# A change to a kernel

A Trainium2 kernel in Tile for eight cores. Each change is traced through the code before it is run; then its result is given, and at the end why.

## The inputs

From the reference program:

~~~python
D_MODEL = 1024
BATCH = 1
SEQ = 256
DEPTH = 1
DEC_BATCH = 1
DEC_SEQ = 1024
PAST_LEN = 128
H_RET = 4
DK_RET = 128
DV_RET = 128
RET_CHUNK = 128
H_HG = 4
DK_HG = 128
DV_HG = 128
HG_CHUNK = 64
N_EXPERTS = 16
CAPACITY_FACTOR = 2
D_EXPERT = 2048
ROPE_BASE = 10000.0
NORM_EPS = 1e-6
RET_QK = H_RET * DK_RET
RET_V = H_RET * DV_RET
HG_K = H_HG * DK_HG
HG_V = H_HG * DV_HG
COL_SIZES = [RET_QK, RET_QK, RET_V, RET_V, HG_K, HG_V, HG_K, HG_K, HG_V, D_MODEL, D_MODEL]
D_IN = int(sum(COL_SIZES))
kernel_name = "hybrid_bidir_retention_hgrn2_ec_moe"
_drawn_inputs = setup_float32
def setup_float32(seed: int = 0) -> dict:
    key = jax.random.key(0)
    ks = jax.random.split(key, 24)
    nrm = lambda k, shape, scale: jax.random.normal(k, shape, jnp.float32) * scale
    gain = lambda k, shape: 1.0 + 0.01 * jax.random.normal(k, shape, jnp.float32)
    L, D = DEPTH, D_MODEL
    return {
        "x_prompt": nrm(ks[0], (BATCH, SEQ, D), 1.0),
        "x_sample": nrm(ks[1], (DEC_BATCH, DEC_SEQ, D), 1.0),
        "c_prompt": nrm(ks[2], (BATCH, D), 1.0),
        "c_sample": nrm(ks[3], (DEC_BATCH, D), 1.0),
        "w_ada": nrm(ks[4], (L, D, 6 * D), 0.5 * D ** -0.5),
        "b_ada": nrm(ks[5], (L, 6 * D), 0.01),
        "g_pre1": gain(ks[6], (L, D)),
        "g_post1": gain(ks[7], (L, D)),
        "w_in": nrm(ks[8], (L, D, D_IN), D ** -0.5),
        "gn_ret": gain(ks[9], (L, RET_V)),
        "gn_hg": gain(ks[10], (L, HG_V)),
        "lb_logits": nrm(ks[11], (L + 1, HG_K), 0.5),
        "w_br_ret": nrm(ks[12], (L, RET_V, D), RET_V ** -0.5),
        "w_br_hg": nrm(ks[13], (L, HG_V, D), HG_V ** -0.5),
        "w_out": nrm(ks[14], (L, D, D), D ** -0.5),
        "g_pre2": gain(ks[15], (L, D)),
        "g_post2": gain(ks[16], (L, D)),
        "w_router": nrm(ks[17], (L, D, N_EXPERTS), D ** -0.5),
        "w_gate": nrm(ks[18], (L, N_EXPERTS, D, D_EXPERT), D ** -0.5),
        "w_up": nrm(ks[19], (L, N_EXPERTS, D, D_EXPERT), D ** -0.5),
        "w_down": nrm(ks[20], (L, N_EXPERTS, D_EXPERT, D), D_EXPERT ** -0.5),
    }
def setup_float32(seed=0):
    import zlib
    import numpy as np
    out = dict(_drawn_inputs(seed))
    spreads = {}
    factors = {'g_pre1': 2.843,
     'g_post1': 3.163,
     'gn_ret': 6.272,
     'gn_hg': 5.029,
     'g_pre2': 2.682,
     'g_post2': 8.0}
    for name, (base, spread) in spreads.items():
        noise = np.random.default_rng([zlib.crc32(name.encode()), seed]).standard_normal(out[name].shape)
        drawn = base * np.exp(spread * noise) if base else spread * noise
        out[name] = __import__('jax').numpy.asarray(drawn.astype(out[name].dtype))
    for name, factor in factors.items():
        out[name] = (out[name] * factor).astype(out[name].dtype)
    return out
def setup_inputs():
    return {k: jnp.asarray(v).astype(jnp.bfloat16) for k, v in setup_float32(0).items()}
~~~

## The kernel

This version passes the check below. Parts that the changes do not touch are left out, as marked.

~~~python
import numpy as np
from concourse import mybir, bass, tile
from concourse.kernels.custom_comms.mesh import tile_mesh_reducescatter_device
from concourse.kernels.custom_comms.operand import DstId, remote_transfer
from concourse.libnrt import (
    TRN2_NUM_CORES_PER_NODE,
    PhysicalAddress,
    get_dma_mask_from_physical,
    logical_to_physical_core_id,
)
F32 = mybir.dt.float32
BF = mybir.dt.bfloat16
F16 = mybir.dt.float16
I32 = mybir.dt.int32
I16 = mybir.dt.int16
A = mybir.AluOpType
AF = mybir.ActivationFunctionType
G8 = [list(range(8))]
EPS = 1e-6
NT = 1680
def input_shard_spec():
    e8 = (None, ("core_a", "core_b", "hbm"), None, None)
    return {
        "x_prompt": (None, "hbm", None),
        "x_sample": (None, "hbm", None),
        "w_gate": e8,
        "w_up": e8,
        "w_down": e8,
    }
def _tables():
    tab = np.zeros((8, 128, NT), np.float32)
    inv = 1.0 / (np.float32(10000.0) ** (np.arange(64, dtype=np.float32) / np.float32(64)))
    for pid in range(8):
# ... lines 34 to 37 left out
        T = tab[pid]
# ... lines 39 to 49 left out
        for n in range(4):
            T[:, 1665 + n] = np.exp(lg * 128 * (n if t else 3 - n))
        T[:, 1672] = np.exp(lg * (127 - i)) * sc
        T[:, 1673] = np.exp(lg * i) * sc
        T[:, 1674] = np.exp(lg * 128)
        T[:, 1675] = 1.0 if t else -1.0
        T[:, 1676] = -T[:, 1675]
    p = np.arange(128)
# ... lines 58 to 67 left out
    for g in range(8):
        R = 2 * (g % 4) + g // 4
# ... lines 70 to 85 left out
def kernel(tc, ins, outs):
# ... lines 87 to 95 left out
    V, S, PE, PO, SP = nc.vector, nc.scalar, nc.tensor, nc.gpsimd, nc.sync
    es = ExitStack()
    def ag(dst, src, pat):
        with tc.collective(replica_groups=G8, shared_outs=[dst], sems=1) as cc:
            inc = cc.remote_dma_broadcast_einops(dst, src, remote_sem=cc.sems[0], repeat=pat)
            cc.wait_inc(cc.sems[0], inc, acquire=[dst])
    def pair(dst, src):
        with tc.collective(replica_groups=G8, shared_outs=[dst], sems=2) as cc:
            passed = cc.remote_sem_update_broadcast(cc.sems[1]).ins
            for arm in tc.SwitchCoreId([mybir.EngineType.Pool], n=4 * TRN2_NUM_CORES_PER_NODE):
                _p2p(cc, arm, arm.logical ^ 1, [(src, dst, 8)])
            cc.wait_inc(cc.sems[0], 8, acquire=[dst])
            cc.wait_inc(cc.sems[1], passed.remote_sem_inc(), acquire=[dst])
    with es:
        per = es.enter_context(tc.tile_pool(name="per", bufs=1))
        ps = es.enter_context(tc.tile_pool(name="ps", bufs=1, space=bass.MemoryType.PSUM))
        w1s, mes, zes = ExitStack(), ExitStack(), ExitStack()
        w1 = w1s.enter_context(tc.tile_pool(name="w1", bufs=1, side="right"))
        wzp = zes.enter_context(tc.tile_pool(name="wzp", bufs=1, side="right"))
        fr = mes.enter_context(tc.tile_pool(name="fr", bufs=1))
        def pst(tag, bufs, shape=(128, 512), dt=F32):
            return ps.tile(list(shape), dt, name=tag, tag=tag, bufs=bufs)
        def psS(shape=(128, 512), dt=F32):
            return pst("s", 3, shape, dt)
        def psP(shape=(128, 512), dt=F32):
            return pst("p", 2, shape, dt)
        def mt(nme, shape=(128, 640), dt=F32, tag=None, bufs=1):
            return fr.tile(list(shape), dt, name=nme, tag=tag or nme, bufs=bufs)
        vr = mt("vr", (100, 128), BF)
        rows = [("c_prompt", 0, 8), ("c_sample", 8, 8), ("g_pre1", 16, 8), ("g_post1", 24, 8),
                ("g_pre2", 32, 8), ("g_post2", 40, 8), ("b_ada", 48, 48)]
        for n, (nm, r, c) in enumerate(rows):
            (SP, S)[n % 2].dma_start(out=vr[r:r + c, :], in_=ins[nm][:, :].rearrange("a (r p) -> (a r) p", p=128))
        S.dma_start(out=vr[96:97, :], in_=ins["gn_ret"][:, bass.ds(h * 128, 128)])
        SP.dma_start(out=vr[97:98, :], in_=ins["gn_hg"][:, bass.ds(h * 128, 128)])
        S.dma_start(out=vr[98:100, :], in_=ins["lb_logits"][:, bass.ds(h * 128, 128)])
        cst = per.tile([128, 514], F32, name="cst")
        PO.dma_start(out=cst[:], in_=cstd[:, :])
        IDF, ONF = cst[:, 0:128], cst[:, 128:256]
        xt = mt("xt", (128, 5, 1024), BF)
# ... lines 136 to 147 left out
        def lw(*nms):
            for nme in nms:
                SP.dma_start(out=wh[:, :, slot[nme], :], in_=wiv[:, :, bass.ds(h * 128 + gcol[nme], 128)])
        lw("ff")
        wz = wzp.tile([128, 8, 2048], BF, name="wz")
        wbr = w1.tile([128, 2, 4, 1024], BF, name="wbr")
        wo = w1.tile([128, 8, 1024], BF, name="wo")
        wr = per.tile([128, 8, 16], BF, name="wr")
        IDB = per.tile([128, 128], BF, name="IDB")
        V.tensor_copy(out=IDB[:], in_=IDF)
        IDH = per.tile([128, 128], F16, name="IDH")
        V.tensor_copy(out=IDH[:], in_=IDF)
        ONB = per.tile([128, 128], BF, name="ONB")
        V.tensor_copy(out=ONB[:], in_=ONF)
        eps = per.tile([128, 1], F32, name="eps")
# ... lines 163 to 165 left out
        vc = per.tile([128, 100], F32, name="vc")
        V.tensor_copy(out=vc[:], in_=pv[:])
# ... lines 168 to 170 left out
        V.tensor_scalar(out=cs[:], in0=cs[:], scalar1=0.5, scalar2=0.5, op0=A.mult, op1=A.add)
        V.tensor_tensor(out=cs[:], in0=cs[:], in1=vc[:, 0:16], op=A.mult)
        ch = mt("ch", (128, 8, 4), F16)
        csv = cs[:].rearrange("p (s k) -> p k s", s=2)
        V.tensor_copy(out=ch[:, :, 0:2], in_=csv)
        V.tensor_tensor(out=ch[:, :, 2:4], in0=csv, in1=ch[:, :, 0:2], op=A.subtract)
        lb = per.tile([128, 4], F32, name="lb")
        V.tensor_tensor(out=lb[:, 3:4], in0=vc[:, 98:99], in1=vc[:, 99:100], op=A.subtract)
        S.activation(out=lb[:, 0:1], in_=lb[:, 3:4], func=AF.Tanh, scale=0.5)
        V.tensor_scalar(out=lb[:, 1:2], in0=lb[:, 0:1], scalar1=-0.25, scalar2=0.25, op0=A.mult, op1=A.add)
        V.tensor_scalar(out=lb[:, 2:3], in0=lb[:, 0:1], scalar1=0.25, scalar2=-0.25, op0=A.mult, op1=A.add)
        V.tensor_scalar(out=lb[:, 3:4], in0=lb[:, 0:1], scalar1=0.25, scalar2=0.75, op0=A.mult, op1=A.add)
        FSC, NFSC, FBI = lb[:, 1:2], lb[:, 2:3], lb[:, 3:4]
        gq = per.tile([128, 2], F32, name="gq")
        V.tensor_scalar(out=gq[:], in0=vc[:, 96:98], scalar1=0.25, scalar2=None, op0=A.mult)
        mods = per.tile([128, 48, 2], F32, name="mods")
        def late_loads(pay):
            dep = pay[0:1, 0, 0:1]
            def ld(out, in_, corner):
                V.tensor_copy(out=corner, in_=dep)
                SP.dma_start(out=out, in_=in_)
            def lwd(*nms):
                for nme in nms:
                    ld(wh[:, :, slot[nme], :], wiv[:, :, bass.ds(h * 128 + gcol[nme], 128)], wh[0:1, 0, slot[nme], 0:1])
# ... lines 195 to 223 left out
        s1 = per.tile([128, 8, 2], F32, name="s1")
        b82 = lambda x: x.unsqueeze(2).to_broadcast([128, 8, 2])
        V.scalar_tensor_tensor(out=s1[:], in0=mods[:, 8:16, :], scalar=1.0, in1=b82(gpre1), op0=A.add, op1=A.mult)
        sh1 = mods[:, 0:8, :]
# ... lines 228 to 230 left out
        for j in range(5):
            if j % 2:
                V.scalar_tensor_tensor(out=jk2[:], in0=xt[:, j, :], scalar=1.0, in1=xt[:, j, :], op0=A.mult, op1=A.mult, accum_out=ss[:, j:j + 1])
            else:
                S.activation(out=jk[:], in_=xt[:, j, :], func=AF.Square, accum_out=ss[:, j:j + 1])
        def rstd_small(dst, src, scale, n):
            S.activation(out=dst, in_=src, func=AF.Sqrt, scale=scale, bias=eps[0:n, :])
            V.reciprocal(out=dst, in_=dst)
# ... lines 239 to 241 left out
        V.tensor_copy(out=rsh[:], in_=rs[:])
        rshf = mt("rshf", (128, 5))
        V.tensor_copy(out=rshf[:], in_=rsh[:])
        rsl = mt("rsl", (128, 5))
        V.tensor_tensor(out=rsl[:], in0=rs[:], in1=rshf[:], op=A.subtract)
        DG = mt("DG", (128, 5, 2, 128), F16, tag="PB")
# ... lines 248 to 262 left out
        V.tensor_copy(out=hT[:, :, 0:128], in_=h32[:])
        V.tensor_tensor(out=hl[:], in0=h32[:], in1=hT[:, :, 0:128], op=A.subtract)
        for k in range(8):
# ... lines 266 to 269 left out
            if k % 2 == 0:
                S.activation(out=hT[:, k, 128:640], in_=pq[:], func=AF.Identity, scale=s1[:, k, 1:2], bias=sh1[:, k, 1:2])
            else:
                V.tensor_scalar(out=hT[:, k, 128:640], in0=pq[:], scalar1=s1[:, k, 1:2], scalar2=sh1[:, k, 1:2], op0=A.mult, op1=A.add)
        ho = w1.tile([128, 8, 160], F16, name="ho")
        hol = w1.tile([128, 8, 32], F16, name="hol")
        V.tensor_copy(out=ho[:, :, 0:32], in_=hT[:, :, bass.ds(h * 32, 32)])
        V.tensor_copy(out=ho[:, :, 32:160], in_=hT[:, :, bass.ds(h * 128 + 128, 128)])
        V.tensor_copy(out=hol[:], in_=hl[:, :, bass.ds(h * 32, 32)])
        sz = w1.tile([128, 8, 2, 128], F16, name="sz")
        szp = w1.tile([128, 8, 2, 32], F32, name="szp")
# ... lines 281 to 293 left out
        def proj(nme):
            a, b = psS(), psP((128, 128))
            i = slot[nme]
            for k in range(8):
                w = wh[:, k, i, :]
                PE.matmul(a[:], w, hT[:, k, 128:640], start=(k == 0), stop=(k == 7))
                PE.matmul(b[:], w, hT[:, k, 0:128], start=(k == 0), stop=False)
                PE.matmul(b[:], w, hl[:, k, :], start=False, stop=(k == 7))
            return a, b
        def rot(nme, tag):
            a, b = proj(nme)
            r = mt("r" + nme, tag=tag)
            sw = mt("sw" + nme, tag="sw")
            for (o, src) in ((0, b), (128, a)):
                n = src.shape[-1]
                S.activation(out=sw[0:64, o:o + n], in_=src[64:128, :], func=AF.Copy)
                S.activation(out=sw[64:128, o:o + n], in_=src[0:64, :], func=AF.Copy)
                V.tensor_tensor(out=r[:, o:o + n], in0=src[:], in1=tab[:, o:o + n], op=A.mult)
            PO.tensor_tensor(out=sw[:], in0=sw[:], in1=tab[:, 640:1280], op=A.mult)
            V.tensor_tensor(out=r[:], in0=r[:], in1=sw[:], op=A.add)
            return r
        PP = mt("PP", (128, 2, 641))
        V.memset(PP[:, :, 0:1], 0.0)
        K1, sig, SG = {}, {}, {}
        for nme, sl in (("ff", 1), ("fb", 0)):
# ... lines 319 to 322 left out
            kx = mt("k" + nme)
            PO.tensor_scalar(out=kx[:], in0=sg[:], scalar1=NFSC, scalar2=FSC, op0=A.mult, op1=A.add)
            K1[sl], sig[sl] = kx, sg
        for nme in ("gr", "gh"):
# ... lines 327 to 340 left out
        VT = mt("VT", (128, 2, 5, 256), tag="wa")
# ... lines 342 to 344 left out
        for j in range(5):
            pn = psS((128, 256))
            for k in range(8):
                w2 = wh[:, k, 1:3, :].rearrange("p a c -> p (a c)")
                PE.matmul(pn[:], hT[:, k, j * 128:j * 128 + 128], w2, start=(k == 0), stop=(k == 7 and j > 0))
                if j == 0:
                    PE.matmul(pn[:], hl[:, k, :], w2, start=False, stop=(k == 7))
            S.activation(out=Vc[:, j, :], in_=pn[:, 0:128], func=AF.Copy, accum_out=vm[:, j:j + 1])
            V.tensor_copy(out=In[:, j, :], in_=pn[:, 128:256])
        V.tensor_scalar(out=vm[:], in0=vm[:], scalar1=1.0 / 128, scalar2=None, op0=A.mult)
        V.tensor_tensor(out=Vc[:], in0=Vc[:], in1=vm[:].unsqueeze(2).to_broadcast([128, 5, 128]), op=A.subtract)
        V.tensor_scalar(out=Vf[:, :, 0:128], in0=Vc[:], scalar1=tab[:, 1672:1673], scalar2=None, op0=A.mult)
        V.tensor_scalar(out=Vf[:, :, 128:256], in0=Vc[:], scalar1=tab[:, 1673:1674], scalar2=None, op0=A.mult)
# ... lines 358 to 361 left out
        KH, QE = {}, {}
        for sl in (1, 0):
# ... lines 364 to 369 left out
            dk = mt(f"dk{sl}")
            sgn = 1.0 if sl == 1 else -1.0
            if sl == 1:
                V.tensor_scalar(out=dk[:], in0=d[:], scalar1=-75.0, scalar2=None, op0=A.max)
                V.tensor_scalar(out=d[:], in0=d[:], scalar1=75.0, scalar2=None, op0=A.min)
            else:
                V.tensor_scalar(out=dk[:], in0=d[:], scalar1=75.0, scalar2=None, op0=A.min)
                V.tensor_scalar(out=d[:], in0=d[:], scalar1=-75.0, scalar2=None, op0=A.max)
            S.activation(out=dk[:], in_=dk[:], func=AF.Exp, scale=-sgn)
            S.activation(out=d[:], in_=d[:], func=AF.Exp, scale=sgn)
            PO.tensor_tensor(out=dk[:], in0=dk[:], in1=K1[sl][:], op=A.mult)
            KH[sl], QE[sl] = dk, d
        mid2 = PP[:, :, 32:640:64]
        V.tensor_tensor(out=e1[:], in0=mid2, in1=PP[:, :, 0:640:64], op=A.subtract)
        V.tensor_tensor(out=e2[:], in0=PP[:, :, 64:641:64], in1=mid2, op=A.subtract)
        V.tensor_tensor(out=gg[:], in0=PP[:, :, 96:640:64], in1=PP[:, :, 32:576:64], op=A.subtract)
# ... lines 386 to 392 left out
        E = mt("E", (128, 2, 4, 128))
        KN = mt("KN", (128, 5, 128))
# ... lines 395 to 405 left out
        V.tensor_copy(out=E[:, :, 0, :], in_=TB[:, 0, :].rearrange("p (a b) -> p a b", a=2))
        V.tensor_copy(out=Rf[:, 2, :], in_=TB[:, 1, 0:128])
        for j in (2, 3, 4):
            o = Rf[:, j + 1, :] if j < 4 else E[:, 0, 1, :]
            V.scalar_tensor_tensor(out=o, in0=Rf[:, j, :], scalar=gC, in1=TB[:, j, 0:128], op0=A.mult, op1=A.add)
        V.tensor_copy(out=Rb[:, 3, :], in_=TB[:, 4, 128:256])
        for j in (3, 2, 1):
            o = Rb[:, j - 1, :] if j > 1 else E[:, 1, 1, :]
            V.scalar_tensor_tensor(out=o, in0=Rb[:, j, :], scalar=gC, in1=TB[:, j, 128:256], op0=A.mult, op1=A.add)
        SS = mt("SS", (128, 2, 10, 128), tag="xt")
        kn = {}
        for sl in (1, 0):
            kn[sl] = mt(f"kn{sl}", (128, 5, 128))
            for j in range(5):
                pk = psP((128, 128))
                PE.transpose(pk[:], KH[sl][:, j * 128:j * 128 + 128], IDF)
                if j % 2:
                    V.tensor_copy(out=kn[sl][:, j, :], in_=pk[:])
                else:
                    S.activation(out=kn[sl][:, j, :], in_=pk[:], func=AF.Copy)
        TP = [psP((128, 2, 128)) for _ in range(2)]
        TS = {1: [pst("ys", 2, (128, 4, 128)) for _ in range(2)], 0: [psS((128, 4, 128)) for _ in range(2)]}
        tmat = lambda sl, c: TP[c][:, sl, :] if c < 2 else TS[sl][c % 2][:, c // 2 - 1, :]
        for c in range(10):
            r = slice(64 * (c % 2), 64 * (c % 2) + 64)
            for sl in (1, 0):
                c_ = c if sl == 1 else (1 - c if c < 2 else 11 - c)
                r = slice(64 * (c_ % 2), 64 * (c_ % 2) + 64)
                PE.matmul(tmat(sl, c_), kn[sl][r, c_ // 2, :], In[r, c_ // 2, :], start=True, stop=True)
# ... lines 435 to 437 left out
        for seg, cc_ in (("p", [0, 1]), ("s", list(range(2, 10)))):
            for n in range(len(cc_)):
                for sl in (1, 0):
                    c = cc_[n] if sl == 1 else cc_[-1 - n]
                    pk = tmat(sl, c)
                    U = mt(f"U{sl}", (128, 128), tag=f"U{sl}", bufs=2)
                    if n == 0:
                        V.tensor_copy(out=U[:], in_=pk)
                    else:
                        pc, pU = st8[sl]
                        gi = min(c, pc)
# ... lines 449 to 451 left out
                    if n == len(cc_) - 1:
                        ee = (e2 if sl == 1 else e1)[:, sl, c:c + 1]
                        V.tensor_scalar(out=E[:, 1 - sl, 2 + (seg == "s"), :], in0=U[:], scalar1=ee, scalar2=None, op0=A.mult)
        snd = mt("snd", (128, 512), tag="kn0")
        V.tensor_copy(out=snd[:], in_=E[:, bass.ds(t, 1), :, :].rearrange("p a b c -> p (a b c)"))
# ... lines 457 to 460 left out
        QBF = mt("QBF", (128, 2, 640), tag="wa")
        QC = mt("QC", tag="KN")
        t5 = lambda o: tab[:, o:o + 128].unsqueeze(1).to_broadcast([128, 5, 128])
        v5 = lambda x: x.rearrange("p (a b) -> p a b", a=5)
        V.tensor_tensor(out=v5(QBF[:, 1, :]), in0=v5(qr[:]), in1=t5(1408), op=A.mult)
        V.tensor_tensor(out=v5(QBF[:, 0, :]), in0=v5(qr[:]), in1=t5(1536), op=A.mult)
        V.tensor_tensor(out=v5(QC[:]), in0=v5(QBF[:, bass.ds(t, 1), :].rearrange("p a b -> p (a b)")),
                        in1=tab[:, 1664:1669].unsqueeze(2).to_broadcast([128, 5, 128]), op=A.mult)
        QCH = mt("QCH", tag="kn1")
        PPf = PP[:].rearrange("p a b -> p (a b)")
        rf = mt("rf", (128, 2))
        V.tensor_copy(out=rf[:, 0:1], in_=PPf[:, bass.ds(t * 513 + 128, 1)])
        V.tensor_copy(out=rf[:, 1:2], in_=PPf[:, bass.ds(t * 129 + 640, 1)])
        V.tensor_scalar(out=rf[:], in0=rf[:], scalar1=tab[:, 1676:1677], scalar2=None, op0=A.mult)
        V.tensor_copy(out=QCH[:], in_=PPf[:, bass.ds(t * 642, 640)])
# ... lines 476 to 479 left out
        V.tensor_tensor(out=QCH[:], in0=QCH[:], in1=qh[:], op=A.mult)
        PT = mt("PT", (128, 5, 128), tag="sw")
        pp = psS()
        pp0 = psP((128, 128))
        for j in range(5):
            o = pp0[:] if j == 0 else pp[:, (j - 1) * 128:j * 128]
            PE.matmul(o, kr[:, j * 128:j * 128 + 128], qr[:, j * 128:j * 128 + 128], start=True, stop=True)
        V.tensor_tensor(out=PT[:, 0, :], in0=pp0[:], in1=tab[:, 1280:1408], op=A.mult)
        V.tensor_tensor(out=PT[:, 1:5, :], in0=pp[:].rearrange("p (a b) -> p a b", a=4),
                        in1=tab[:, 1280:1408].unsqueeze(1).to_broadcast([128, 4, 128]), op=A.mult)
# ... lines 490 to 494 left out
        for sl, po in ((1, pf), (0, pb)):
            for c in range(10):
# ... lines 497 to 499 left out
                if sl == 1:
                    PE.matmul(po[b0:b0 + 64, n, 32:64], kh[:, c0:c0 + 64], qe[:, hi], start=True, stop=True)
                    PE.matmul(po[b0:b0 + 32, n, 0:32], kh[:, lo], qe[:, lo], start=True, stop=True)
                    PE.matmul(po[b0 + 32:b0 + 64, n, 0:32], kh[:, hi], zz[:], start=True, stop=True)
                else:
                    PE.matmul(po[b0:b0 + 64, n, 0:32], kh[:, c0:c0 + 64], qe[:, lo], start=True, stop=True)
                    PE.matmul(po[b0 + 32:b0 + 64, n, 32:64], kh[:, hi], qe[:, hi], start=True, stop=True)
                    PE.matmul(po[b0:b0 + 32, n, 32:64], kh[:, lo], zz[:], start=True, stop=True)
        PB = mt("PB", (128, 5, 128))
        V.memset(PB[:], 0.0)
        mb = lambda o: cst[:, o:o + 64].unsqueeze(1).to_broadcast([128, 5, 64])
        V.tensor_tensor(out=PH2[:], in0=pb[:], in1=mb(320), op=A.mult)
        for b0 in (0, 64):
# ... lines 513 to 517 left out
        yp = pst("yp", 1, (128, 256))
        yro = lambda j: yp[:, 0:128] if j == 0 else yrs[:, (j - 1) * 128:j * 128]
        yho = lambda j: yp[:, 128:256] if j == 0 else yhs[:, (j - 1) * 128:j * 128]
        for j in range(5):
            o, qs = yro(j), slice(j * 128, j * 128 + 128)
# ... lines 523 to 525 left out
            if 1 <= j <= 3:
                PE.matmul(o, Rb[:, j, :], QBF[:, 0, qs], start=False, stop=False)
            PE.matmul(o, Sin[:, 0 if j == 0 else 1, :], QC[:, qs], start=False, stop=True)
        for n in range(5):
            o = yho(n)
            PE.matmul(o, In[:, n, :], PB[:, n, :], start=True, stop=False)
            for c in (2 * n, 2 * n + 1):
# ... lines 533 to 536 left out
                if c not in (1, 9):
                    PE.matmul(oc, SS[:, 0, c, :], QE[0][:, qs], start=False, stop=False)
            PE.matmul(o, Sin[:, 2 if n == 0 else 3, :], QCH[:, n * 128:n * 128 + 128], start=False, stop=True)
        yb = mt("yb", (128, 8, 384), F16, tag="wh")
        PO.memset(yb[:], 0.0)
        ybv = yb[:].rearrange("p (h t) f -> p t h f", t=2)[:, bass.ds(t, 1), :, :].rearrange("p a h f -> p (a h) f")
        RT = mt("RT", (128, 10))
# ... lines 544 to 553 left out
            V.scalar_tensor_tensor(out=sg[:, 0:128], in0=sg[:, 0:128], scalar=gq[:, m:m + 1], in1=yp[:, po:po + 128], op0=A.mult, op1=A.mult)
            V.scalar_tensor_tensor(out=sg[:, 128:640], in0=sg[:, 128:640], scalar=gq[:, m:m + 1], in1=ys[:], op0=A.mult, op1=A.mult)
        for m, nme in enumerate(("gr", "gh")):
            pr = psS()
            pr0 = psP((128, 128))
            for j in range(5):
                o = pr0[:] if j == 0 else pr[:, (j - 1) * 128:j * 128]
                PE.matmul(o, RT[:, 5 * m + j:5 * m + j + 1].to_broadcast([128, 128]), IDF, start=True, stop=True)
            sg = SG[nme]
            h4 = lambda x: x.rearrange("p (h f) -> p h f", h=4)
            V.tensor_tensor(out=sg[:, 0:128], in0=sg[:, 0:128], in1=pr0[:], op=A.mult)
            yhi = mt(f"yhi{m}", (128, 128), F16)
            V.tensor_copy(out=yhi[:], in_=sg[:, 0:128])
            V.tensor_copy(out=ybv[:, :, m * 160:m * 160 + 32], in_=h4(yhi[:]))
            V.tensor_tensor(out=ybv[:, :, 320 + m * 32:352 + m * 32], in0=h4(sg[:, 0:128]), in1=h4(yhi[:]), op=A.subtract)
            V.tensor_tensor(out=ybv[:, :, m * 160 + 32:m * 160 + 160], in0=h4(sg[:, 128:640]), in1=h4(pr[:]), op=A.mult)
        zes.close()
        yrp = w1s.enter_context(tc.tile_pool(name="yrp", bufs=1, side="right"))
        yr = yrp.tile([128, 8, 384], F16, name="yr")
        with tc.collective(replica_groups=G8, shared_outs=[yr[:]], sems=1) as cc:
            inc = cc.remote_dma_broadcast_einops(yr[:], yb[:], remote_sem=cc.sems[0], rearrange="R p S f -> S p R f")
            cc.wait_inc(cc.sems[0], inc, acquire=[yr[:]])
        mes.close()
        ma = es.enter_context(tc.tile_pool(name="ma", bufs=1))
        x1n = ma.tile([128, 2, 1024], F32, name="x1n")
        gp2n = ma.tile([128, 2, 1024], F16, name="gp2n")
        chunks = {}
        def load_chunk(pool, tag, e, kind, q, dep=None):
            tl = pool.tile([128, 4096], BF, name=f"{kind}{e}{q}", tag=tag, bufs=1)
            if dep is not None:
                V.tensor_copy(out=tl[0:1, 0:1], in_=dep)
            if kind == "d":
                v = tl[:].rearrange("p (k c) -> p k c", k=4)
                src = ins["w_down"][0, e].rearrange("(k p) c -> p k c", p=128)[:, q * 4:q * 4 + 4, :]
            else:
                v = tl[:].rearrange("p (k c) -> p k c", k=8)
                src = ins["w_gate" if kind == "g" else "w_up"][0, e].rearrange("(k p) c -> p k c", p=128)[:, :, q * 512:q * 512 + 512]
            SP.dma_start(out=v, in_=src)
            chunks[(e, kind, q)] = v
        rp = es.enter_context(tc.tile_pool(name="rp", bufs=1))
        bes = ExitStack()
        bp = bes.enter_context(tc.tile_pool(name="bp", bufs=1, side="right"))
        xo = bp.tile([128, 2, 1024], BF, name="xo")
        S.dma_start(out=xo[:, 0, :], in_=ins["x_sample"][0, bass.ds(h * 128, 128), :])
        S.dma_start(out=xo[0:32, 1, :], in_=ins["x_prompt"][0, bass.ds(h * 32, 32), :])
        x1 = bp.tile([128, 8, 160], F32, name="x1")
        pxs = psP((128, 8, 128), BF)
        pxp = psP((128, 8, 32), BF)
        for k in range(8):
            PE.transpose(pxs[:, k, :], xo[:, 0, k * 128:k * 128 + 128], IDB[:])
            PE.transpose(pxp[:, k, :], xo[0:32, 1, k * 128:k * 128 + 128], IDB[0:32, 0:32])
        V.tensor_copy(out=x1[:, :, 32:160], in_=pxs[:])
        V.tensor_copy(out=x1[:, :, 0:32], in_=pxp[:])
        gp1 = bp.tile([128, 8, 2], F32, name="gp1")
        V.tensor_tensor(out=gp1[:], in0=mods[:, 16:24, :], in1=b82(gpost1), op=A.mult)
        s2 = bp.tile([128, 8, 2], F32, name="s2")
        V.scalar_tensor_tensor(out=s2[:], in0=mods[:, 32:40, :], scalar=1.0, in1=b82(gpre2), op0=A.add, op1=A.mult)
        gv = bp.tile([128, 3, 8, 2], F16, name="gv")
        V.tensor_tensor(out=gv[:, 0], in0=mods[:, 40:48, :], in1=b82(gpost2), op=A.mult)
        V.tensor_copy(out=gv[:, 1], in_=mods[:, 24:32, :])
        V.tensor_tensor(out=gv[:, 2], in0=mods[:, 24:32, :], in1=gv[:, 1], op=A.subtract)
        sh2n = bp.tile([128, 2, 1024], F16, name="sh2n")
        for i, dst in ((0, gp2n), (1, sh2n)):
            for s_ in range(2):
                for k2 in range(2):
                    px = psS()
                    for k4 in range(4):
                        PE.matmul(px[:, k4 * 128:k4 * 128 + 128], gv[:, i, k2 * 4 + k4, s_:s_ + 1].to_broadcast([128, 128]), IDH[:], start=True, stop=True)
                    S.activation(out=dst[:, 1 - s_, k2 * 512:k2 * 512 + 512], in_=px[:], func=AF.Copy)
        shw = bp.tile([128, 2, 16], F32, name="shw")
        for s_ in range(2):
            px = psP((128, 16))
            for k in range(8):
                for i in (1, 2):
                    PE.matmul(px[:], gv[:, i, k, s_:s_ + 1].to_broadcast([128, 128]), wr[:, k, :], start=(k == 0 and i == 1), stop=(k == 7 and i == 2))
            V.tensor_copy(out=shw[:, s_, :], in_=px[:])
        yo = bp.tile([128, 4, 384], F16, name="yo")
        V.tensor_copy(out=yo[:], in_=yr[:].rearrange("p (h t) f -> p t h f", t=2)[:, bass.ds(t, 1), :, :].rearrange("p a h f -> p (a h) f"))
        for q in range(4):
            load_chunk(ma, f"c{2 * q}", 0, "g", q, yo[0:1, 0, 0:1])
            load_chunk(ma, f"c{2 * q + 1}", 0, "u", q, yo[0:1, 0, 0:1])
        mg = bp.tile([128, 8, 160], F16, name="mg")
        mgl = bp.tile([128, 8, 32], F16, name="mgl")
        mp = bp.tile([128, 8, 32], F32, name="mp")
        for m in range(8):
            pbk = psS((128, 2, 160))
            for br in range(2):
                for k in range(4):
                    w = wbr[:, br, k, m * 128:m * 128 + 128]
                    if k == 3:
                        PE.matmul(pbk[:, br, 0:32], w, yo[:, k, 320 + br * 32:352 + br * 32], start=False, stop=False)
                    PE.matmul(pbk[:, br, :], w, yo[:, k, br * 160:br * 160 + 160], start=(k == 0), stop=(k == 3))
                    if k < 3:
                        PE.matmul(pbk[:, br, 0:32], w, yo[:, k, 320 + br * 32:352 + br * 32], start=False, stop=False)
            gm = bp.tile([128, 2, 160], F32, name="gm", tag="gm", bufs=2)
            V.scalar_tensor_tensor(out=gm[:, :, 32:160], in0=sz[:, m], scalar=1.0, in1=pbk[:, :, 32:160], op0=A.add, op1=A.mult)
            V.scalar_tensor_tensor(out=gm[:, :, 0:32], in0=szp[:, m], scalar=1.0, in1=pbk[:, :, 0:32], op0=A.add, op1=A.mult)
            V.tensor_tensor(out=mg[:, m, :], in0=gm[:, 0, :], in1=gm[:, 1, :], op=A.add)
            V.tensor_tensor(out=mp[:, m, :], in0=gm[:, 0, 0:32], in1=gm[:, 1, 0:32], op=A.add)
            V.tensor_tensor(out=mgl[:, m, :], in0=mp[:, m, :], in1=mg[:, m, 0:32], op=A.subtract)
        zs = bp.tile([128, 8, 160], F32, name="zs")
        sq = bp.tile([128, 8, 160], BF, name="sq")
        pms = psP((128, 160))
        SEG = ((0, slice(0, 32)), (1, slice(32, 160)))
        for m in range(8):
            pz = psS((128, 160))
            for k in range(8):
                w = wo[:, k, m * 128:m * 128 + 128]
                if k == 7:
                    PE.matmul(pz[:, 0:32], w, mgl[:, k, :], start=False, stop=False)
                PE.matmul(pz[:], w, mg[:, k, :], start=(k == 0), stop=(k == 7))
                if k < 7:
                    PE.matmul(pz[:, 0:32], w, mgl[:, k, :], start=False, stop=False)
            S.activation(out=sq[:, m, :], in_=pz[:], func=AF.Square)
            for s_, c_ in SEG:
                V.tensor_scalar(out=zs[:, m, c_], in0=pz[:, c_], scalar1=gp1[:, m, s_:s_ + 1], scalar2=None, op0=A.mult)
            if m > 0:
                PE.matmul(pms[:], ONB[:], sq[:, m - 1, :], start=(m == 1), stop=False)
        PE.matmul(pms[:], ONB[:], sq[:, 7, :], start=False, stop=True)
        r1 = bp.tile([128, 160], F32, name="r1")
        S.activation(out=r1[:], in_=pms[:], func=AF.Sqrt, scale=1.0 / 1024, bias=eps[:])
        V.reciprocal(out=r1[:], in_=r1[:])
        x1h = bp.tile([128, 8, 160], F16, name="x1h")
        x1l = bp.tile([128, 8, 160], F16, name="x1l")
        pss, psp = psP((128, 1)), psP((32, 1))
        for k4 in range(4):
            kk = slice(2 * k4, 2 * k4 + 2)
            V.tensor_tensor(out=zs[:, kk, :], in0=zs[:, kk, :], in1=r1[:].unsqueeze(1).to_broadcast([128, 2, 160]), op=A.mult)
            V.tensor_tensor(out=x1[:, kk, :], in0=x1[:, kk, :], in1=zs[:, kk, :], op=A.add)
            S.activation(out=sq[:, kk, :], in_=x1[:, kk, :], func=AF.Square)
            for s_, c_ in SEG:
                n = c_.stop - c_.start
                V.tensor_tensor(out=zs[:, kk, c_], in0=x1[:, kk, c_], in1=s2[:, kk, s_:s_ + 1].to_broadcast([128, 2, n]), op=A.mult)
            S.activation(out=x1h[:, kk, :], in_=zs[:, kk, :], func=AF.Copy)
            V.tensor_tensor(out=x1l[:, kk, :], in0=zs[:, kk, :], in1=x1h[:, kk, :], op=A.subtract)
        af = per.tile([128, 2, 16], F32, name="af")
        V.memset(af[:], 0.0)
        h2n = bp.tile([128, 2, 1056], I16, name="h2n")
        sm = bp.tile([128, 2, 4], F32, name="sm")
        for i, (s_, c_) in enumerate(SEG[::-1]):
            n = c_.stop - c_.start
            pss = psP((128, 17))
            for k in range(8):
                PE.matmul(pss[0:n, 0:1], sq[:, k, c_], ONB[:, 0:1], start=(k == 0), stop=(k == 7))
            for k in range(8):
                PE.matmul(pss[0:n, 1:17], x1h[:, k, c_], wr[:, k, :], start=(k == 0), stop=False)
                PE.matmul(pss[0:n, 1:17], x1l[:, k, c_], wr[:, k, :], start=False, stop=(k == 7))
            r2, mxl, sme = (sm[0:n, i, q:q + 1] for q in range(3))
            S.activation(out=r2, in_=pss[0:n, 0:1], func=AF.Sqrt, scale=1.0 / 1024, bias=eps[0:n, :])
            V.reciprocal(out=r2, in_=r2)
            lg = bp.tile([128, 16], F32, name=f"lg{i}")
            V.scalar_tensor_tensor(out=lg[0:n, :], in0=pss[0:n, 1:17], scalar=r2, in1=shw[0:n, s_, :], op0=A.mult, op1=A.add)
            V.tensor_reduce(out=mxl, in_=lg[0:n, :], axis=mybir.AxisListType.X, op=A.max)
            V.tensor_scalar(out=mxl, in0=mxl, scalar1=-1.0, scalar2=None, op0=A.mult)
            S.activation(out=af[0:n, i, :], in_=lg[0:n, :], func=AF.Exp, bias=mxl, accum_out=sme)
            V.reciprocal(out=sme, in_=sme)
            V.tensor_scalar(out=af[0:n, i, :], in0=af[0:n, i, :], scalar1=sme, scalar2=None, op0=A.mult)
        afa = per.tile([128, 8, 32], F32, name="afa")
        ag(afa[:], af[:].rearrange("p a b -> p (a b)"), "R p f -> S p R f")
        hall = nc.dram_tensor("hall", [1024, 1056], I16)
        halp = nc.dram_tensor("halp", [256, 1056], I16)
# ... lines 715 to 725 left out
        ams = rp.tile([128, 8, 2], F32, name="ams")
        amp = rp.tile([128, 2, 2], F32, name="amp")
# ... lines 728 to 732 left out
        rid = rp.tile([128, 1280], F16, name="rid")
        S.dma_start(out=rid[:], in_=ridd[:, :].to_broadcast([128, 1280]))
        IOT, IOT32 = cst[:, 512:513], cst[:, 513:514]
        TRI = cst[:, 384:512]
        PTs = [rp.tile([128, 1024], BF, name=f"PTs{j}") for j in range(2)]
        PTp = rp.tile([64, 256], BF, name="PTp")
        idx = rp.tile([128, 2, 3], F32, name="idx")
        idi = rp.tile([128, 2, 2], I32, name="idi")
        gat = rp.tile([128, 2, 2], F32, name="gat")
        xe = []
        def rank(j):
            row = rp.tile([128, 1280], F32, name="row", tag="row", bufs=1)
# ... lines 745 to 755 left out
            def cmps(N, g, aj, o, outs_):
                cmp = rp.tile([128, 1024], BF, name="cmp", tag="cmp", bufs=2)
                eqt = rp.tile([128, 128], BF, name="eqt", tag="eqt", bufs=2)
# ... lines 759 to 776 left out
            jkk = rp.tile([128, 512], F32, name="jkk", tag="jkk", bufs=1)
            V.scalar_tensor_tensor(out=jkk[0:32, 0:256], in0=rkp[0:32, :], scalar=IOT[0:32, :], in1=rid[0:32, 1024:1280], op0=A.is_equal, op1=A.mult, accum_out=idx[0:32, j, 2:3])
            V.tensor_copy(out=idi[0:32, j, 1:2], in_=idx[0:32, j, 2:3])
            for g in range(8):
                yield from cmps(1024, g, ams[:, g, j:j + 1], 0, [rk0, rk1])
            yield
            for q, rk in ((0, rk0), (1, rk1)):
                V.scalar_tensor_tensor(out=jkk[:], in0=rk[:], scalar=IOT, in1=rid[:, q * 512:q * 512 + 512], op0=A.is_equal, op1=A.mult, accum_out=idx[:, j, q:q + 1])
            V.tensor_tensor(out=idi[:, j, 0:1], in0=idx[:, j, 0:1], in1=idx[:, j, 1:2], op=A.add)
            yield
            xg = rp.tile([128, 1056], I16, name=f"xg{j}", tag="xg", bufs=1)
            xgp = rp.tile([32, 1056], I16, name=f"xgp{j}", tag="xgp", bufs=1)
            PO.indirect_dma_start(xgp[:], None, halp[:, :], bass.IndirectOffsetOnAxis(ap=idi[0:32, j, 1:2], axis=0))
            PO.indirect_dma_start(xg[:], None, hall[:, :], bass.IndirectOffsetOnAxis(ap=idi[:, j, 0:1], axis=0))
            V.tensor_scalar(out=PTs[j][:, 0:512], in0=rk0[:], scalar1=IOT, scalar2=None, op0=A.is_equal)
            V.tensor_scalar(out=PTs[j][:, 512:1024], in0=rk1[:], scalar1=IOT, scalar2=None, op0=A.is_equal)
            V.tensor_scalar(out=PTp[pj, :], in0=rkp[pj, :], scalar1=IOT32[pj, :], scalar2=None, op0=A.is_equal)
            yield "gathered"
            px = psS((128, 8, 128), BF)
            pq = psP((128, 8, 32), BF)
            for k in range(8):
                PE.transpose(pq[:, k, :], xgp[:, k * 128:k * 128 + 128].bitcast(BF), IDB[0:32, 0:32])
            for k in range(8):
                PE.transpose(px[:, k, :], xg[:, k * 128:k * 128 + 128].bitcast(BF), IDB[:])
            xe_ = rp.tile([128, 8, 160], BF, name=f"xe{j}")
            V.tensor_copy(out=xe_[:, :, 128:160], in_=pq[:])
            V.tensor_copy(out=xe_[:, :, 0:128], in_=px[:])
            V.tensor_copy(out=gat[:, j, 0:1], in_=xg[:, 1024:1056].bitcast(F32)[:, bass.ds(pid * 2 + j, 1)])
            V.tensor_copy(out=gat[pj, j, 1:2], in_=xgp[:, 1024:1056].bitcast(F32)[:, bass.ds(pid * 2 + j, 1)])
            xe.append(xe_)
            xgs.append(xg)
        xgs = []
        for _ in rank(0):
            pass
        xg0 = xgs[0]
        for k2 in range(2):
            px, pq = psP(), psP()
            for k4 in range(4):
                k = k2 * 4 + k4
                PE.transpose(px[:, k4 * 128:k4 * 128 + 128], x1[:, k, 32:160], IDF)
                PE.transpose(pq[0:32, k4 * 128:k4 * 128 + 128], x1[:, k, 0:32], IDF)
            S.activation(out=x1n[:, 0, k2 * 512:k2 * 512 + 512], in_=px[:], func=AF.Copy)
            S.activation(out=x1n[0:32, 1, k2 * 512:k2 * 512 + 512], in_=pq[0:32, :], func=AF.Copy)
        bes.close()
        w1s.close()
        mo = es.enter_context(tc.tile_pool(name="mo", bufs=1, side="right"))
        for q in range(4):
            load_chunk(mo, f"r{q}", 0, "d", q, xg0[0:1, 0:1].bitcast(BF))
        for q in range(2):
            load_chunk(mo, f"r{4 + 2 * q}", 1, "g", q, xg0[0:1, 0:1].bitcast(BF))
            load_chunk(mo, f"r{5 + 2 * q}", 1, "u", q, xg0[0:1, 0:1].bitcast(BF))
        for q in range(2, 4):
            load_chunk(ma, f"c{2 * q - 4}", 1, "g", q)
            load_chunk(ma, f"c{2 * q - 3}", 1, "u", q)
        for q in range(4):
            load_chunk(ma, f"c{4 + q}", 1, "d", q)
        es.enter_context(tc.manual_schedule())
        yes = [mo.tile([128, 1024], BF, name=f"yes{j}") for j in range(2)]
        yep = mo.tile([64, 1024], BF, name="yep")
        act = mo.tile([128, 16, 160], BF, name="act")
        yT = mo.tile([128, 8, 160], BF, name="yT")
        CH = ((0, 512), (512, 256), (768, 256))
        tl8 = lambda nm, i, dh, n=128: mo.tile([n, 8, CH[dh][1]], BF, name=nm, tag=f"r{4 * (dh % 2) + i}", bufs=1)
        fin = {}
        def combine(dh):
            d0, dn = CH[dh]
            ds_ = slice(d0, d0 + dn)
            snds, sndp = tl8(f"snds{dh}", 0, dh), tl8(f"sndp{dh}", 1, dh, 32)
            rcvs, rcvp = tl8(f"rcvs{dh}", 2, dh), tl8(f"rcvp{dh}", 3, dh, 32)
            nb = 512 // dn
            for q in range(2 // nb):
                pc = psS((128, nb, dn))
                for b in range(nb):
                    tt = q * nb + b
                    PE.matmul(pc[:, b, :], PTp[:, tt * 128:tt * 128 + 128], yep[:, ds_], start=True, stop=True)
                for hh in range(4):
                    o, i_ = sndp[:, 2 * hh + q:2 * hh + q + nb, :], pc[32 * hh:32 * hh + 32]
                    if hh % 2:
                        V.tensor_copy(out=o, in_=i_)
                    else:
                        S.activation(out=o, in_=i_, func=AF.Copy)
            for q in range(8 // nb):
                pc = psS((128, nb, dn))
                for b in range(nb):
                    R = q * nb + b
                    g = (R % 2) * 4 + R // 2
                    for j in range(2):
                        PE.matmul(pc[:, b, :], PTs[j][:, g * 128:g * 128 + 128], yes[j][:, ds_], start=(j == 0), stop=(j == 1))
                o = snds[:, q * nb:q * nb + nb, :]
                if q % 2:
                    V.tensor_copy(out=o, in_=pc[:])
                else:
                    S.activation(out=o, in_=pc[:], func=AF.Copy)
            with tc.collective(replica_groups=G8, shared_outs=[rcvs[:], rcvp[:]], sems=1) as cc:
                inc = cc.remote_dma_broadcast_einops(rcvs[:], snds[:], remote_sem=cc.sems[0], rearrange="R p S f -> S p R f")
                inc += cc.remote_dma_broadcast_einops(rcvp[:], sndp[:], remote_sem=cc.sems[0], rearrange="R p S f -> S p R f")
                cc.wait_inc(cc.sems[0], inc, acquire=[rcvs[:], rcvp[:]])
            fin[dh] = (rcvs, rcvp)
        r3 = mo.tile([128, 2, 4], F32, name="rms3")
        jf = mo.tile([128, 2, 1024], F32, name="jf")
        jq = mo.tile([128, 512], BF, name="jq")
        def total(dh):
            d0, dn = CH[dh]
            ds_ = slice(d0, d0 + dn)
            for i, (rc, n) in enumerate(zip(fin[dh], (128, 32))):
                pt = pst("ys", 2, (128, dn))
                for r in range(8):
                    PE.matmul(pt[0:n, :], IDB[0:n, 0:n], rc[:, r, :], start=(r == 0), stop=(r == 7))
                S.activation(out=jq[0:n, 0:dn], in_=pt[0:n, :], func=AF.Square, accum_out=r3[0:n, i, dh:dh + 1])
                V.tensor_tensor(out=jf[0:n, i, ds_], in0=pt[0:n, :], in1=gp2n[0:n, i, ds_], op=A.mult)
        rk1g, gathered = rank(1), False
        for j in range(2):
            if j == 1:
                for _ in rk1g:
                    pass
            for f in range(16):
                if j == 0 and not gathered:
                    gathered = next(rk1g) == "gathered"
                pa = psS((128, 2, 160))
                q, c0 = f // 4, (f % 4) * 128
                for kind, i in (("g", 0), ("u", 1)):
                    for k in range(8):
                        PE.matmul(pa[:, i, :], chunks[(j, kind, q)][:, k, c0:c0 + 128], xe[j][:, k, :], start=(k == 0), stop=(k == 7))
                sl_ = mo.tile([128, 160], F32, name="sl", tag="sl", bufs=2)
                S.activation(out=sl_[:], in_=pa[:, 0, :], func=AF.Silu)
                V.tensor_tensor(out=act[:, f, :], in0=sl_[:], in1=pa[:, 1, :], op=A.mult)
            if j == 0:
                while not gathered:
                    gathered = next(rk1g) == "gathered"
            pj = slice(32 * j, 32 * j + 32)
            for dh, (d0, dn) in enumerate(CH):
                nm = dn // 128
                for m in range(d0 // 128, d0 // 128 + nm):
                    pd = psS((128, 160))
                    for f in range(16):
                        PE.matmul(pd[:], chunks[(j, "d", f // 4)][:, f % 4, m * 128:m * 128 + 128], act[:, f, :], start=(f == 0), stop=(f == 15))
                    S.activation(out=yT[:, m, :], in_=pd[:], func=AF.Copy)
                ds_ = slice(d0, d0 + dn)
                pt = psP((128, dn), BF)
                pt2 = psP((64, dn), BF)
                for m in range(nm):
                    PE.transpose(pt[:, m * 128:m * 128 + 128], yT[:, d0 // 128 + m, 0:128], IDB[:])
                    PE.transpose(pt2[pj, m * 128:m * 128 + 128], yT[:, d0 // 128 + m, 128:160], IDB[:])
                V.tensor_scalar(out=yes[j][:, ds_], in0=pt[:], scalar1=gat[:, j, 0:1], scalar2=None, op0=A.mult)
                V.tensor_scalar(out=yep[pj, ds_], in0=pt2[pj, :], scalar1=gat[pj, j, 1:2], scalar2=None, op0=A.mult)
                if j == 1:
                    if dh == 0:
                        S.activation(out=r3[0:1, 0, 3:4], in_=eps[0:1, :], func=AF.Sqrt)
                    if dh == 2:
                        total(0)
                    combine(dh)
        total(1)
        total(2)
        fo = [mo.tile([128, 2, 512], BF, name=f"fo{a}") for a in range(2)]
        fs = [ma.tile([128, 8, 512], BF, name=f"fs{a}", tag=f"c{a}", bufs=1) for a in range(2)]
        fp = [ma.tile([32, 8, 512], BF, name=f"fp{a}", tag=f"c{2 + a}", bufs=1) for a in range(2)]
        for x in fs + fp:
            PO.memset(x[:], 0.0)
        rr = r3[:, :, 3]
        for i, n in ((0, 128), (1, 32)):
            V.tensor_tensor(out=rr[0:n, i:i + 1], in0=r3[0:n, i, 0:1], in1=r3[0:n, i, 1:2], op=A.add)
            V.tensor_tensor(out=rr[0:n, i:i + 1], in0=rr[0:n, i:i + 1], in1=r3[0:n, i, 2:3], op=A.add)
            rstd_small(rr[0:n, i:i + 1], rr[0:n, i:i + 1], 1.0 / 1024, n)
        with tc.collective(replica_groups=G8, shared_outs=[x[:] for x in fs + fp], sems=2) as cc:
            for a in range(2):
                ds_ = slice(a * 512, a * 512 + 512)
                for i, n in ((0, 128), (1, 32)):
                    V.scalar_tensor_tensor(out=fo[a][0:n, i, :], in0=jf[0:n, i, ds_], scalar=rr[0:n, i:i + 1], in1=x1n[0:n, i, ds_], op0=A.mult, op1=A.add)
                for arm in tc.SwitchCoreId([mybir.EngineType.Pool], n=4 * TRN2_NUM_CORES_PER_NODE):
                    rk = arm.logical % 8
                    _p2p(cc, arm, arm.logical - rk, [(fo[a][:, 0, :], fs[a][:, rk, :], 6),
                                                     (fo[a][0:32, 1, :], fp[a][:, rk, :], 2)], a)
                    if rk == 0 and a == 1:
                        for b in range(2):
                            cc.wait_inc(cc.sems[b], 64, acquire=[fs[b][:], fp[b][:]])
        for a in range(2):
            ds_ = slice(a * 512, a * 512 + 512)
            for tt in range(2):
                SP.dma_start(out=outs[1][0, tt * 512:tt * 512 + 512, ds_].rearrange("(h p) d -> p h d", p=128), in_=fs[a][:, tt:8:2, :])
                S.dma_start(out=outs[0][0, tt * 128:tt * 128 + 128, ds_].rearrange("(h p) d -> p h d", p=32), in_=fp[a][:, tt:8:2, :])
~~~

## The check

Each version is built for the chip and then run in the instruction-level simulator with its race detector on. The run must end, and the outputs must be finite and agree with the reference within bounds. A version can fail by a data race, a semaphore race, a deadlock, NaN or inf, wrong values, a read of memory that it has not written, or a refusal by the build. The simulator fills memory that was never written with NaN and refuses most reads of bytes that still belong to an earlier tile. Tile gives a tile its slot at its first write; tiles of one tag take their slots in the order in which the code first writes them, while other ready work may be reordered; a deadlock over slots is found when the kernel is built.

## Change 1, to the kernel above

~~~diff
--- before.py
+++ after.py
@@ -592,7 +592,7 @@
             chunks[(e, kind, q)] = v
         rp = es.enter_context(tc.tile_pool(name="rp", bufs=1))
         bes = ExitStack()
-        bp = bes.enter_context(tc.tile_pool(name="bp", bufs=1, side="right"))
+        bp = bes.enter_context(tc.tile_pool(name="bp", bufs=1))
         xo = bp.tile([128, 2, 1024], BF, name="xo")
         S.dma_start(out=xo[:, 0, :], in_=ins["x_sample"][0, bass.ds(h * 128, 128), :])
         S.dma_start(out=xo[0:32, 1, :], in_=ins["x_prompt"][0, bass.ds(h * 32, 32), :])
@@ -670,6 +670,10 @@
             if m > 0:
                 PE.matmul(pms[:], ONB[:], sq[:, m - 1, :], start=(m == 1), stop=False)
         PE.matmul(pms[:], ONB[:], sq[:, 7, :], start=False, stop=True)
+        w1s.close()
+        r2p = es.enter_context(tc.tile_pool(name="r2p", bufs=1, side="right"))
+        for q in range(4):
+            load_chunk(r2p, f"r{q}", 0, "d", q)
         r1 = bp.tile([128, 160], F32, name="r1")
         S.activation(out=r1[:], in_=pms[:], func=AF.Sqrt, scale=1.0 / 1024, bias=eps[:])
         V.reciprocal(out=r1[:], in_=r1[:])
@@ -818,13 +822,11 @@
             S.activation(out=x1n[:, 0, k2 * 512:k2 * 512 + 512], in_=px[:], func=AF.Copy)
             S.activation(out=x1n[0:32, 1, k2 * 512:k2 * 512 + 512], in_=pq[0:32, :], func=AF.Copy)
         bes.close()
-        w1s.close()
-        mo = es.enter_context(tc.tile_pool(name="mo", bufs=1, side="right"))
-        for q in range(4):
-            load_chunk(mo, f"r{q}", 0, "d", q, xg0[0:1, 0:1].bitcast(BF))
+        mo = es.enter_context(tc.tile_pool(name="mo", bufs=1))
         for q in range(2):
-            load_chunk(mo, f"r{4 + 2 * q}", 1, "g", q, xg0[0:1, 0:1].bitcast(BF))
-            load_chunk(mo, f"r{5 + 2 * q}", 1, "u", q, xg0[0:1, 0:1].bitcast(BF))
+            pl = (r2p, mo)[q]
+            load_chunk(pl, f"r{4 + 2 * q}", 1, "g", q, xg0[0:1, 0:1].bitcast(BF))
+            load_chunk(pl, f"r{5 + 2 * q}", 1, "u", q, xg0[0:1, 0:1].bitcast(BF))
         for q in range(2, 4):
             load_chunk(ma, f"c{2 * q - 4}", 1, "g", q)
             load_chunk(ma, f"c{2 * q - 3}", 1, "u", q)
@@ -836,7 +838,7 @@
         act = mo.tile([128, 16, 160], BF, name="act")
         yT = mo.tile([128, 8, 160], BF, name="yT")
         CH = ((0, 512), (512, 256), (768, 256))
-        tl8 = lambda nm, i, dh, n=128: mo.tile([n, 8, CH[dh][1]], BF, name=nm, tag=f"r{4 * (dh % 2) + i}", bufs=1)
+        tl8 = lambda nm, i, dh, n=128: (mo if dh % 2 and i > 1 else r2p).tile([n, 8, CH[dh][1]], BF, name=nm, tag=f"r{4 * (dh % 2) + i}", bufs=1)
         fin = {}
         def combine(dh):
             d0, dn = CH[dh]
@@ -930,8 +932,6 @@
         fo = [mo.tile([128, 2, 512], BF, name=f"fo{a}") for a in range(2)]
         fs = [ma.tile([128, 8, 512], BF, name=f"fs{a}", tag=f"c{a}", bufs=1) for a in range(2)]
         fp = [ma.tile([32, 8, 512], BF, name=f"fp{a}", tag=f"c{2 + a}", bufs=1) for a in range(2)]
-        for x in fs + fp:
-            PO.memset(x[:], 0.0)
         rr = r3[:, :, 3]
         for i, n in ((0, 128), (1, 32)):
             V.tensor_tensor(out=rr[0:n, i:i + 1], in0=r3[0:n, i, 0:1], in1=r3[0:n, i, 1:2], op=A.add)
~~~

### Trace

1. The hunks in order.
   - H1: pool `bp` moves from the right side to the left, above `per`, `ma`, `rp`.
   - H2: after the last `pms` matmul, `w1s.close()` (pools `w1` and `yrp`) moves up. A new right pool `r2p` opens, and `load_chunk(r2p, f"r{q}", 0, "d", q)` loads r0..r3 with no `dep`.
   - H3: the old close, the old right `mo` and its r0..r3 loads go. `mo` opens on the left; r4, r5 go to `r2p` and r6, r7 to `mo`.
   - H4: `tl8` picks `mo` only for `dh % 2 and i > 1`, else `r2p`.
   - H5: `PO.memset(x[:], 0.0)` over `fs + fp` (tags c0..c3 of `ma`) is removed.

2. H1, pool nesting. The left stack is `per`, `ma`, `rp`, `bp`. `bes.close()` pops `bp` before `mo` opens on the left, so the top is popped first. On the right, `w1s.close()` pops `yrp`, then `w1`, and nothing lies above them now that `bp` is left. At the end `es` unwinds `mo`, then `r2p`, then `rp` and `ma`: each is the top of its side. `rp` gains tiles while `bp` is open above it; `ma` already gained c0..c7 while `rp` lay above it in the passing version. `bp` now reuses bytes of the closed `fr`, and its first writes come after `mes.close()`, so Tile's release dependencies cover them.

3. H2, early close. Does anything read a `w1` or `yrp` tile after the close? The tiles seen are `wbr`, `wo`, `ho`, `hol`, `sz`, `szp` and `yr`. `yr` is last read by the copy to `yo`; `wbr`, `sz` and `szp` in the first `for m in range(8)`; `wo` in the second, at `w = wo[:, k, m * 128:m * 128 + 128]`. All precede the `pms` matmul with `stop=True`. The router reads `wr` and `ONB`, which belong to `per`. `ho` and `hol` serve the projection lines that are left out, which must fill `sz` before `gm` reads it. No later reader is printed.

4. H2, the missing `dep`. The removed copy `V.tensor_copy(out=tl[0:1, 0:1], in_=dep)` delayed each load until `xg0` had arrived. Without it the SP DMA is the first write of r0..r3. Could it overwrite `wo` while PE still reads it? The released tiles' last accessors are what Tile orders a new tile's first write behind, so the DMA waits for those matmuls. Those matmuls depend on earlier loads, not later ones, so the SP queue has no cycle. Remote arrivals into `yr` were ended by `cc.wait_inc(cc.sems[0], inc, acquire=[yr[:]])` before `yo` read it.

5. Space in the middle phase, from the printed tiles per partition. `ma` is 8192 + 4096 + 8·8192 = 77824. `rp` is about 28.5 thousand and `bp` about 41.2 thousand. `r2p` is 6·8192 = 49152, against 48128 seen in `w1` plus `yrp`. So the middle phase grows by about 1 KiB over the earlier peak. In the last phase `mo` without r0..r5 is about 44.8 thousand and `r2p` 49152; their sum is what the old `mo` held, so that phase is unchanged. That unchanged phase is larger than the middle one by about 3.6 thousand bytes on the printed tiles. An exact total cannot be formed, because lines 715 to 732 and others are left out; nothing printed points to an overflow.

6. H3 and H4, tag by tag.
   - `pl = (r2p, mo)[q]`: q=0 puts r4 and r5 in `r2p`; q=1 puts r6 and r7 in `mo`.
   - `tl8` with dh=0: `snds0`, `sndp0`, `rcvs0`, `rcvp0` take r0..r3 in `r2p`.
   - dh=1: i=0,1 take r4, r5 in `r2p`; i=2,3 take r6, r7 in `mo`.
   - dh=2: r0..r3 again.

   Each tag therefore stays in one pool and reuses its chunk's slot. At j=1, r0..r3 held `chunks[(0, "d", 0..3)]`, all read in the j=0 pass. r4..r7 held gate and up quarters 0 and 1 of expert 1, read before the down loop. `total(0)` reads `rcvs0` and `rcvp0` before `combine(2)` rewrites r2 and r3. The largest size, 8·512·2 = 8192 bytes, equals a chunk's.

7. H3, the first write of r6: the `dep` copy into `mo` waits for released `bp` bytes. The last `bp` readers are the `x1` transposes, written earlier and not dependent on r6. This closes without a cycle.

8. H5. Who writes `fs` and `fp` before they are read? The removed memset wrote all four tiles on every core. The remaining writer is `_p2p(cc, arm, arm.logical - rk, [(fo[a][:, 0, :], fs[a][:, rk, :], 6), ...], a)`. The body of `_p2p` is left out, but its call site names the destination.
   - Core 0: rk=0, destination 0, column 0.
   - Core 3: rk=3, destination 3−3 = 0, column 3.
   - Core 7: destination 0, column 7.

   All eight senders target the group's rank 0. The count agrees: `cc.wait_inc(cc.sems[b], 64, ...)` stands under `if rk == 0 and a == 1`, and 64 = 8 senders × (6 + 2). Core 0 thus receives all eight columns of `fs[a]` and `fp[a]`; cores 1 to 7 receive nothing.

9. Who reads them? The closing loop `SP.dma_start(out=outs[1]..., in_=fs[a][:, tt:8:2, :])` and the `S.dma_start` from `fp[a]` stand outside any `SwitchCoreId` arm. Every core executes them. On core 1, at a=0, tt=0, the DMA reads columns 0, 2, 4, 6 of `fs[0]`.

10. What is in those bytes on core 1? `fs[0]` has tag c0, last held by `chunks[(1, "g", 2)]` from `load_chunk(ma, f"c{2 * q - 4}", 1, "g", q)` at q=2. `fp[0]` has tag c2, last held by `chunks[(1, "g", 3)]`. With 8·512 = 4096 elements against the chunk's 4096, every byte read by `fs` is an old weight. The values are finite, so NaN is not what appears. They still hold another tile's data, and the simulator refuses such a read.

11. Could `shared_outs=[x[:] for x in fs + fp]` or the `acquire` count as a write? Those give the build its order and the tile its slot, but on cores 1 to 7 no instruction stores into it. Could the stale data be harmless because only core 0's copy matters? The zeros that those cores wrote before suggest their outputs are not compared, but refusal of the read does not depend on that comparison.

12. H5, core 0. Could remote data land in c0 while core 0 still reads its chunk? The collective declares `fs` and `fp` shared; `rcvs` and `rcvp` rely on the same declaration with no memset. Nothing printed shows a race.

13. Weighing. The pool moves, early close and retagging hold on the printed lines. The removed memset leaves cores 1 to 7 reading slots that still hold expert 1's gate and up chunks, on every schedule. The forecast is a refused stale read in the closing output DMAs. The remaining doubt is whether the collective's claim on `fs` and `fp` passes ownership of the bytes without a store.

Verdict before the run: it reads memory that it has not written, or goes out of bounds (chance of passing: 27 in 100).

### Result

The version read memory that it had not written, or went out of bounds.

~~~text
concourse.bass_interp.WorkerFailure: Worker process crashed during simulation: 3 (exit code 1), 4 (exit code 1), 5 (exit code 1), 7 (exit code 1), 8 (exit code 1)
Worker 3 raised RuntimeError: Attempt to read data for sbuf tensor fs0_4130 (id: 284) accessed memory that's potentially conflicting with
- g12_2782 (line 582, id: 197)
(The other workers' errors are in this exception's `raised`, and on stderr.)
~~~

## Trying a fix

Steps 8 to 10 found it: fs0 in the message is `fs[0]` in slot c0, and g12 is expert 1's gate chunk, quarter 2, which held c0. The removed `PO.memset` was the only local write of `fs` and `fp` before the closing DMAs; all four tiles need it back.

~~~diff
--- before.py
+++ after.py
@@ -933,4 +933,6 @@
         fs = [ma.tile([128, 8, 512], BF, name=f"fs{a}", tag=f"c{a}", bufs=1) for a in range(2)]
         fp = [ma.tile([32, 8, 512], BF, name=f"fp{a}", tag=f"c{2 + a}", bufs=1) for a in range(2)]
+        for x in fs + fp:
+            PO.memset(x[:], 0.0)
         rr = r3[:, :, 3]
         for i, n in ((0, 128), (1, 32)):
~~~

Every core again writes all of `fs` and `fp` before the collective and the output DMAs, as in the passing version, and no space is added. The pool moves stay. The failing run reached a read of fs0, so the build accepted their space and slots. What could still show is a race that the first fault hid, around the early loads into `r2p` or the retagged receive tiles; the printed order gives no sign of one. Chance of passing: 88 in 100.

The patched version passed the check.

The run confirms that the restored zero fill cures the stale read, and that the pool moves, early close and retagging pass together, none tested alone; the patched version was not run on a chip. It gives up H5. By the printed code the fill could also stand right after expert 1's gate and up matmuls, the last readers of c0 to c3. "The only local write" is too wide: rank 0 also sends to itself (`arm.logical - rk`).

## Why change 1 failed

The deciding rule, that the simulator refuses most reads of bytes that still belong to an earlier tile, comes from the check. A declared count or a shared buffer stores nothing. Before the change, `PO.memset(x[:], 0.0)` protected the seven cores that receive no sends.

A chip would send old weights to those cores' outputs (not run). The printed code does not show whether those outputs are used.

The trace in hindsight. The forecast was right. The deciding steps 8 to 10 hold. Step 8 rested on the call site of the unprinted `_p2p`; the message agrees with it. The result settles the doubt that step 13 left open: declaring `fs` in `shared_outs` does not stand in for a store. Step 5's space total and step 3's late readers of `w1` rested on left-out lines. The patched version keeps the pool moves and passes, which settles both for the simulator. The log lists five crashed workers, not seven; it does not say why the rest are absent.

To carry over. When a zero fill is removed from a buffer that a per-core switch fills by remote sends, list which cores receive those sends and whether every core still reads the buffer afterwards.
